# A change to a kernel

A Trainium2 kernel in raw Bass. Each change is traced through the code before it is run; then its result is given, and at the end why.

## The inputs

From the reference program:

~~~python
D_MODEL = 1024
BATCH = 1
SEQ = 512
DEPTH = 2
POOL_WIDTH = D_MODEL // 4
FOURIER_WIDTH = D_MODEL // 4
ATTN_WIDTH = D_MODEL // 2
POOL_WINDOWS = (2, 4, 8, 16)
N_POOL_GROUPS = len(POOL_WINDOWS)
POOL_GROUP_DIM = POOL_WIDTH // N_POOL_GROUPS
N_FOURIER_GROUPS = 4
FOURIER_GROUP_DIM = FOURIER_WIDTH // N_FOURIER_GROUPS
ATTN_HEADS = 4
ATTN_HEAD_DIM = ATTN_WIDTH // (2 * ATTN_HEADS)
ATTN_V_DIM = 2 * ATTN_HEAD_DIM
Q_BLOCK = 128
D_FF = 2816
IN_COLS = POOL_WIDTH + FOURIER_WIDTH + 3 * ATTN_WIDTH
NORM_EPS = 1e-6
HEAD_DIM = 64
N_HEADS_MOBA = 6
N_HEADS_DIL = 6
N_HEADS_MEM = 4
D_MOBA = N_HEADS_MOBA * HEAD_DIM
D_DIL = N_HEADS_DIL * HEAD_DIM
D_MEM = N_HEADS_MEM * HEAD_DIM
D_MIX = D_MOBA + D_DIL + D_MEM
D_IN = 4 * D_MOBA + 4 * D_DIL + 2 * D_MEM
N_MEM = 256
MOBA_BLOCK = 256
MOBA_TOPK = 3
MOBA_Q_CHUNK = 32
DIL_PATTERNS = ((128, 1), (512, 4), (2048, 16))
ROPE_THETA = 10000.0
EPS = 1e-6
_drawn_inputs = setup_inputs
def setup_inputs(seed=0):
    out = dict(first_inputs(seed))
    for name, value in second_inputs(seed + 1).items():
        if name != "x":
            out[name + "_2"] = value
    return out
def setup_inputs(seed=0):
    import zlib
    import numpy as np
    out = dict(_drawn_inputs(seed))
    spreads = {}
    factors = {'mem_2': 2.718, 'norm_g_2': 8.0, 'mem_norm_g_2': 8.0, 'qk_g_2': 8.0}
    for name, (base, spread) in spreads.items():
        noise = np.random.default_rng([zlib.crc32(name.encode()), seed]).standard_normal(out[name].shape)
        drawn = base * np.exp(spread * noise) if base else spread * noise
        out[name] = __import__('jax').numpy.asarray(drawn.astype(out[name].dtype))
    for name, factor in factors.items():
        out[name] = (out[name] * factor).astype(out[name].dtype)
    return out
~~~

## The kernel

This version passes the check below. Parts that the changes do not touch are left out, as marked.

~~~python
from contextlib import ExitStack
import math
import numpy as np
import concourse.bass as bass
from concourse import mybir
F32 = mybir.dt.float32
F32R = mybir.dt.float32r
ALU = mybir.AluOpType
ACT = mybir.ActivationFunctionType
AX_X = mybir.AxisListType.X
P = 128
D = 1024
T = 512
KB = D // P
TB = T // P
LAYERS = 2
FF = 2816
FB = FF // P
PANEL = 2048
LO_PARTS = 4
EPS = 1e-6
MASKED = -1e30
UP_PANELS = FB
DOWN_PANELS = FB // 2
FFN_PANELS = UP_PANELS + DOWN_PANELS
MIX_PANELS = 12
OUT_PANELS = 4
LAYER1_PANELS = 2 * FFN_PANELS + MIX_PANELS + OUT_PANELS
GROUPS = 8
LAYER2_PANELS = 2 * GROUPS + OUT_PANELS
BASE2 = LAYERS * LAYER1_PANELS
ALL_PANELS = BASE2 + LAYERS * LAYER2_PANELS
SPARE_PANELS = 2
DOWN_ORDER = [4, 5, 6, 7, 0, 1, 2, 3]
DONE_ORDER = [0, 1, 4, 6, 7, 5, 2, 3]
WARM = 6
X_PAIRS = [0, 4, 6, 2]
SUM_BANK = 4
MEAN_BLOCK = 3
HEADS1 = 4
UNITS1 = HEADS1 * TB
SLOPES = [2.0 ** (-8.0 * (i + 1) / HEADS1) for i in range(HEADS1)]
PAD = 8
WINDOWS = (2, 4, 8, 16)
TOE = 2 * T - P
G_FFN1, G_MIX, G_FFN2, G_POOL, G_HEAD, G_KEEP, G_LAM, NV1 = 0, 8, 16, 24, 26, 30, 31, 32
G_NORM, G_MEM, G_QK, NV2 = 0, 8, 16, 32
C_ID, C_MEAN, C_HALF, C_HEAD = range(4)
NC = 4 * P + 1
MIX_ORDER = (
    [("a", c, 0) for c in range(2)]
    + [("f", c, 1 if c else None) for c in range(2)]
    + [("q", c, 2 + c // 2 if c % 2 else None) for c in range(4)]
    + [("fc", t, 4 if t == 3 else None) for t in range(4)]
    + [("k", c, 5 + c // 2 if c % 2 else None) for c in range(4)]
    + [("v", t, 8 if t == 3 else None) for t in range(4)]
    + [("yf", c, 10 if c else None) for c in range(2)]
    + [("pool", c, None) for c in range(2)]
    + [("four", c, 11 if c else None) for c in range(2)]
)
BEFORE1 = 20
MIX_UNITS = [(kind, c, i % 4 if i < BEFORE1 else 2 + c, ends) for i, (kind, c, ends) in enumerate(MIX_ORDER)]
MEAN_STEPS = {UNITS1 - 4: 0, UNITS1 - 2: 1, UNITS1 + 1: 2, UNITS1 + 5: 3}
MEAN_BANKS = (2, 3, 2, 3)
FILL_STEPS = {5: 20, 7: 21, 8: 22, 9: 23, 10: 24, 11: 25}
NORM_STEPS = {UNITS1 + 1: 0, UNITS1 + 2: 1, UNITS1 + 4: 2, UNITS1 + 7: 3}
WHOLE = ("q", "k", "v")
NORMED = ("a", "f")
NU = len(MIX_UNITS)
NORMED_BEFORE = [sum(u[0] in NORMED for u in MIX_UNITS[:i]) for i in range(NU + 1)]
SPLIT_BEFORE = [sum(u[0] not in WHOLE for u in MIX_UNITS[:i]) for i in range(NU + 1)]
READY_BEFORE = [sum(u[3] is None for u in MIX_UNITS[:i]) for i in range(NU + 1)]
READY1 = READY_BEFORE[NU]
STEPS = 8
MEM_UNITS = 2 * TB
GROUP_PAIRS = GROUPS - 2
UNITS2 = MEM_UNITS + GROUP_PAIRS * TB
class Stage:
    def __init__(self, l, gi, branch):
        self.l, self.gi, self.branch = l, gi, branch
        self.memory = branch is None
        self.last = gi == GROUPS - 1
        if self.memory:
            self.every, self.widths = 1, [256] * MEM_UNITS
            self.u0, self.outs0 = UNITS2 * l, GROUPS * l
        else:
            self.every, self.widths = 2, [P * (b + 1) for b in range(TB)]
            self.u0 = UNITS2 * l + MEM_UNITS + TB * (gi - 2)
            self.outs0 = GROUPS * l + gi
LAG_ATT = 1
LAG_TR = 2
LAG_OUT = 3
LAG_Y = 4
Y_ORDER = [6, 7, 0, 1, 2, 3, 4, 5]
def lagged(here, before, s, lag):
    i = s - lag
    stage = here if i >= 0 else before
    i %= STEPS
    if stage is None or s - lag >= STEPS or i % stage.every:
        return None
    return stage, i // stage.every
def ends_group(u):
    return u % TB == TB - 1
def run_stages(l, step, producer, last=None, tail=None):
    before = None
    for gi in range(1, GROUPS):
        here = Stage(l, gi, None if gi == 1 else (gi - 2) // 3)
        produce = producer(l, gi) if gi + 1 < GROUPS else last
        for s in range(STEPS):
            step(here, before, s, produce)
        before = here
    for s in range(LAG_Y):
        step(None, before, s, tail)
def shape_constants():
    i = np.arange(P)
    consts = np.zeros((P, NC), np.float64)
    consts[:, C_ID * P:(C_ID + 1) * P] = np.eye(P)
    consts[:, C_MEAN * P:(C_MEAN + 1) * P] = 1.0 / D
    consts[:, C_HALF * P:(C_HALF + 1) * P] = (i[:, None] // 64 == i[None] // 64) / 64.0
    consts[:, C_HEAD * P:(C_HEAD + 1) * P] = 1.0 / P
    consts[:, NC - 1] = EPS
    lag = i[:, None] + (T - P) - np.arange(TOE)[None]
    dist = np.abs(lag)
    causal = np.where(lag >= 0, 0.0, MASKED)
    count = ((lag <= 128).astype(int) + (lag % 4 == 0) + (lag % 16 == 0)) * (lag >= 0)
    dilated = np.where(count > 0, np.log(np.maximum(count, 1)), MASKED)
    t = np.arange(T)
    recip = np.zeros((P, 2, T))
    for g, w in enumerate(WINDOWS):
        cnt = np.minimum(t + w - 1 - w // 2 + 1, T) - np.maximum(t - w // 2, 0)
        recip[64 * (g % 2):64 * (g % 2) + 64, g // 2] = 1.0 / cnt
    inv = (10000.0 ** (-np.arange(32, dtype=np.float32) / np.float32(32))).astype(np.float32)
    ang = (t.astype(np.float32)[:, None] * inv[None]).astype(np.float32).astype(np.float64)
    sign = np.where(i % 64 < 32, -1.0, 1.0)[:, None]
    rope = np.stack([np.cos(ang).T[i % 32], sign * np.sin(ang).T[i % 32]], 1)
    c64 = 2 * np.pi * np.outer(np.arange(64), np.arange(64)) / 64
    chan = np.zeros((P, 2, P))
    for g in range(2):
        s = slice(64 * g, 64 * g + 64)
        chan[s, 0, s] = np.cos(c64) / 8
        chan[s, 1, s] = np.sin(c64) / 8
    cs = 2 * np.pi * (np.outer(t, t) % T) / T
    seq = np.stack([np.cos(cs), -np.sin(cs)]) / math.sqrt(T)
    seq = seq.reshape(2, TB, P, T).transpose(0, 2, 1, 3).reshape(2, P, PANEL)
    f = np.float32
    return {
        "consts": consts.astype(f), "dist": dist.astype(f),
        "masks": np.stack([-causal, -dilated], 1).reshape(P, 2 * TOE).astype(f),
        "recip": recip.reshape(P, 2 * T).astype(f), "rope": rope.reshape(P, 2 * T).astype(f),
        "chan": chan.reshape(P, 2 * P).astype(f), "seq": seq.astype(f),
    }
def build(nc, x, mem, stream, vecs, consts, dist, masks, recip, rope, out):
    ctx = ExitStack()
    with ctx:
        def sb(name, shape, dt=F32, stack=ctx):
            return stack.enter_context(nc.sbuf_tensor(name, shape, dt))
        def sem(name):
            return ctx.enter_context(nc.semaphore(name))
        ffn = ExitStack()
        hid_hi = sb("hid_hi", [P, FB, T], F32R, ffn)
        hid_lo = sb("hid_lo", [P, FB, T], F32R, ffn)
        ffn.close()
        first = ExitStack()
        sb("first_hid", [P, FB * T + 14 * T], F32, first)
        mem_sb = sb("mem_sb", [P, TB, T], F32, first)
        mem_sqs = sb("mem_sqs", [P, TB, T], F32, first)
        first.close()
        mix = ExitStack()
        q_sb = sb("q_sb", [P, HEADS1, T], F32, mix)
        k_sb = sb("k_sb", [P, HEADS1, T], F32, mix)
        v_sb = sb("v_sb", [P, TB, 512], F32, mix)
        fc_hi = sb("fc_hi", [P, TB, 512], F32R, mix)
        fc_lo = sb("fc_lo", [P, TB, 512], F32R, mix)
        f_hi = sb("f_hi", [P, 2, T], F32R, mix)
        f_lo = sb("f_lo", [P, 2, T], F32R, mix)
        m_hi = sb("m_hi", [P, 2, T], F32R, mix)
        m_lo = sb("m_lo", [P, 2, T], F32R, mix)
        bias = sb("bias", [P, 2, TOE], F32, mix)
        dist_sb = sb("dist_sb", [P, TOE], F32, mix)
        prob1 = sb("prob1", [P, 2, 2, T], F32, mix)
        pool = ExitStack()
        rec_sb = sb("rec_sb", [P, 2, T], F32, pool)
        apad = sb("apad", [P, 2, T + 2 * PAD], F32, pool)
        win = sb("win", [P, 2, T + 2 * PAD], F32, pool)
        pool.close()
        att1 = sb("att1", [P, 2, T], F32, mix)
        at_sb = sb("at_sb", [P, TB, T], F32, mix)
        mix.close()
        two = ExitStack()
        memn = sb("memn", [P, KB, 256], F32, two)
        vp = sb("vp", [P, TB, 2, P], F32, two)
        rope_sb = sb("rope_sb", [P, 2, T], F32, two)
# ... lines 193 to 245 left out
        def const(i):
            return cst[:, i * P:(i + 1) * P]
        ps = ctx.enter_context(nc.psum_tensor("ps", [P, 8, 512], F32))
# ... lines 249 to 339 left out
            def turn(l, gi, j):
                rot = 12 * l + 2 * (gi - 2) + j
                sp.wait_ge(xs_ready, rot + 1)
                if rot:
                    sp.wait_ge(hn_rot, rot)
                for i in range(4):
                    o, n = 32 * i, 32 * (i ^ 1)
                    sp.dma_start(hraw[o:o + 32, 1, :], xs[n:n + 32, j, :]).then_inc(turned, 16)
# ... lines 348 to 359 left out
        def _(gp):
            with gp.Fori(0, (ALL_PANELS + SPARE_PANELS) // 2) as i:
                for s in range(2):
                    for part in range(LO_PARTS):
                        if part % 2 == 0:
                            gp.wait_ge(hi_split, 4 * i + 2 * s + part // 2 + 1)
                        c = slice(PANEL // LO_PARTS * part, PANEL // LO_PARTS * (part + 1))
                        gp.tensor_tensor(w_lo[:, s, c], raw[:, s, c], w_hi[:, s, c].bitcast(F32),
                                         ALU.subtract).then_inc(lo_split, 1)
        @block.tensor
        def _(pe):
            def three(dst, l_hi, l_lo, r_hi, r_lo, first, last):
                pe.matmul(dst, l_hi, r_hi, start=first, stop=False)
                pe.matmul(dst, l_hi, r_lo, start=False, stop=False)
                return pe.matmul(dst, l_lo, r_hi, start=False, stop=last)
            def panel(p):
                pe.wait_ge(lo_split, LO_PARTS * (p + 1))
            def part(p, q):
                pe.wait_ge(lo_split, LO_PARTS * p + q + 1)
            def first_panel(n, p, s):
                part(p, 0)
                pe.wait_ge(x_ready, 8 * n + 2)
                w = [t[:, s, :].rearrange("p (k g n) -> p k g n", k=KB, g=2) for t in (w_hi, w_lo)]
                for i, k in enumerate(DONE_ORDER):
                    if i in (2, 3):
                        part(p, i)
                    pe.wait_ge(h_ready, 8 * n + i + 1)
                    for g in range(2):
                        mm = three(ps[:, g, :], w[0][:, k, g, :], w[1][:, k, g, :],
                                   h_hi[:, k, :], h_lo[:, k, :], i == 0, i == KB - 1)
                mm.then_inc(panel_done, 1)
            def square_mean(n):
                pe.wait_ge(square_sum, n + 1)
                pe.matmul(ps[:, SUM_BANK, :], const(C_MEAN), sq[:, 0, :], start=True, stop=True).then_inc(mean_ready, 1)
            def up(p, c, s, n=None):
                panel(p)
                w = [t[:, s, :].rearrange("p (k g n) -> p k g n", k=KB, g=2) for t in (w_hi, w_lo)]
                for k in range(KB):
                    if n is not None and k == MEAN_BLOCK:
                        if n == 0:
                            pe.wait_ge(in_cst, 16)
                        square_mean(n)
                    for g in range(2):
                        mm = three(ps[:, 2 * (c % 2) + g, :], w[0][:, k, g, :], w[1][:, k, g, :],
                                   h_hi[:, k, :], h_lo[:, k, :], k == 0, k == KB - 1)
                mm.then_inc(panel_done, 1)
# ... lines 406 to 421 left out
                def two_up(i):
                    for c in range(2):
                        pe.wait_ge(gate_up_out, FB * F + 2 * i + c - 1)
                        up(p0 + 2 * i + c, c, (odd + c) % 2)
# ... lines 426 to 454 left out
            def project(j, g, s, k, i):
                w = [t[:, s, :].rearrange("p (k g n) -> p k g n", k=KB, g=2) for t in (w_hi, w_lo)]
                return three(ps[:, DONE_ORDER[2 * j + g], :], w[0][:, i, g, :], w[1][:, i, g, :],
                             h_hi[:, k, :], h_lo[:, k, :], i == 0, i == KB - 1)
            def mixer1(l, n, p0):
                lo0 = NU * l
                def finish(i, mm):
                    mm.then_inc(unit_ready if MIX_UNITS[i][3] is None else panel_done, 1)
                def free_bank(i):
                    pe.wait_ge(unit_lo, lo0 + i - 3)
                def feature_major(i, j):
                    w = [t[:, (j + 1) % 2, :].rearrange("p (k g n) -> p k g n", k=KB, g=2) for t in (w_hi, w_lo)]
                    for g in range(2):
                        if i + g >= 4:
                            free_bank(i + g)
                        for k in range(KB):
                            if g == 0 and k % 2 == 0:
                                part(p0 + j, k // 2)
                            mm = three(ps[:, MIX_UNITS[i + g][2], :], w[0][:, k, g, :], w[1][:, k, g, :],
                                       h_hi[:, k, :], h_lo[:, k, :], k == 0, k == KB - 1)
                        finish(i + g, mm)
                    return i + 2
# ... lines 477 to 513 left out
                def yf(p, e, c, ts):
                    w = [t[:, e, :].rearrange("p (t n) -> p t n", t=TB) for t in (w_hi, w_lo)]
                    s = slice(256 * c + P * e, 256 * c + P * e + P)
                    for t in ts:
                        if c == 0:
                            part(p, t)
                        mm = three(ps[:, 2 + c, :], fc_hi[:, t, s], fc_lo[:, t, s],
                                   w[0][:, t, :], w[1][:, t, :], e == 0 and t == 0, e == 1 and t == TB - 1)
                    return mm
# ... lines 523 to 555 left out
                            panel(p0 + MIX_PANELS + 1)
                            for g in range(2):
                                if g:
                                    pe.wait_ge(s_oms, HEADS1 * (l + 1))
                                for k in range(KB - 1):
                                    project(1, g, 0, k, k)
                    if s in FILL_STEPS:
                        finish(FILL_STEPS[s], mm)
                pe.wait_ge(unit_lo, lo0 + BEFORE1)
                u0 = UNITS1 * l
                for s in range(UNITS1 + 6):
                    if s < UNITS1:
                        h, b = units1[s]
                        for j in range(2):
                            if s >= 1:
                                pe.wait_ge(s_max, 2 * (u0 + s) + j - 1)
                            r, c = slice(64 * j, 64 * j + 64), slice(P * b, P * b + P)
                            mm = pe.matmul(ps[:, j, :], q_sb[r, h, c], k_sb[r, h, :], start=True, stop=True)
                            mm.then_inc(s_scores, 1)
                    if 3 <= s <= UNITS1 + 2:
                        u = s - 3
                        pe.wait_ge(s_att, u0 + u + 1)
                        if u >= 2:
                            pe.wait_ge(s_thi, u0 + u - 1)
                        for kb in range(TB):
                            mm = pe.transpose(ps[:, 4 + u % 2, P * kb:P * kb + P],
                                              att1[:, u % 2, P * kb:P * kb + P], const(C_ID))
                        mm.then_inc(s_tr, 1)
                    if s >= 5 and (s - 5) % 2 == 1 and s - 5 < UNITS1:
                        h, b = units1[s - 5]
                        pe.wait_ge(s_thi, u0 + s - 4)
                        if h >= 2 and b == 1:
                            pe.wait_ge(s_osq, HEADS1 * l + h - 1)
                            pe.wait_ge(s_oraw, (HEADS1 - 1) * l + h - 1)
                        q = slice(P * (b - 1), P * (b + 1))
                        for kb in range(TB):
                            c = slice(P * h, P * h + P)
                            mm = pe.matmul(ps[:, 6 + h % 2, q], v_sb[:, kb, c], at_sb[:, kb, q],
                                           start=kb == 0, stop=kb == TB - 1)
                        mm.then_inc(s_o, 1)
                    if s in MEAN_STEPS:
                        h = MEAN_STEPS[s]
                        pe.wait_ge(s_osq, HEADS1 * l + h + 1)
                        if h < 2:
                            pe.wait_ge(unit_lo, lo0 + NU - 1 + h)
                        if h >= 2:
                            pe.wait_ge(s_oms, HEADS1 * l + h - 1)
                        pe.matmul(ps[:, MEAN_BANKS[h], :], const(C_HEAD), sq[:, h % 2, :],
                                  start=True, stop=True).then_inc(s_osum, 1)
                    fill(s)
                project_out(p0 + MIX_PANELS, 1, lambda k: pe.wait_ge(s_y, HEADS1 * l + k - 3),
                            begun=(KB - 1, KB - 1, 0, 0), frees=True)
            def chunk_slices(s):
                return [t[:, s, :].rearrange("p (k g n) -> p k g n", k=KB, g=2) for t in (w_hi, w_lo)]
            def mem_chunk(c, p, act_hi, act_lo, width):
                w = chunk_slices(c // 2)
                for k in range(KB):
                    if c % 2 == 0 and k % 2 == 0:
                        part(p + c // 2, k // 2)
                    mm = three(ps[:, c, 0:width], w[0][:, k, c % 2, :], w[1][:, k, c % 2, :],
                               act_hi[:, k, :], act_lo[:, k, :], k == 0, k == KB - 1)
                mm.then_inc(panel_done if c % 2 else chunk_ready, 1)
            def head_mean(G, j, width):
                pe.wait_ge(hn_in, 2 * G + j + 1)
                pe.matmul(ps[:, 5 + 2 * j, 0:width], const(C_HALF), sq[:, j, 0:width],
                          start=True, stop=True).then_inc(hn_mm, 1)
            def scores(stage, u):
                b, w = u % TB, slice(0, stage.widths[u])
                c = slice(P * b, P * b + P)
                for h in range(2):
                    r = slice(64 * h, 64 * h + 64)
                    if stage.memory:
                        q, k = mq[r, u // TB, c], km[r, u // TB, w]
                    else:
                        q, k = qk[r, 0, c], qk[r, 1, w]
                    mm = pe.matmul(ps[:, h, w], q, k, start=True, stop=True)
                return mm
            def outputs(stage, u):
                kbs = 2 if stage.memory else TB
                for kb in range(kbs):
                    for h in range(2):
                        r = slice(64 * h, 64 * h + 64)
                        if stage.memory:
                            c, v = slice(0, T), vm[:, kb, u // TB, h, r]
                        else:
                            c, v = slice(P * kb, T), vp[:, kb, h, r]
                        mm = pe.matmul(ps[r, 5, c], v, pt[:, h, kb, c], start=kb == 0, stop=kb == kbs - 1)
                return mm
            def attention_step(here, before, s, produce):
                unit = lagged(here, before, s, 0)
                if unit:
                    stage, u = unit
                    if s == 0 and not here.memory:
                        pe.wait_ge(hn_out, GROUPS * here.l + here.gi + 1)
                    if u and stage.memory:
                        pe.wait_ge(t_exp, stage.u0 + u)
                    elif not stage.memory:
                        pe.wait_ge(t_exp if u == 0 and before.memory else t_max, stage.u0 + u)
                    scores(stage, u).then_inc(t_scores, 1)
                unit = lagged(here, before, s, LAG_OUT)
                if unit and ends_group(unit[1]):
                    stage, u = unit
                    pe.wait_ge(t_thi, stage.u0 + u + 1)
                    if not stage.memory:
                        pe.wait_ge(v_thi, 7 * stage.l + stage.gi)
                    elif u >= TB:
                        pe.wait_ge(t_y, stage.outs0 + 1)
                    outputs(stage, u).then_inc(t_o, 1)
                unit = lagged(here, before, s, LAG_TR)
                if unit:
                    stage, u = unit
                    pe.wait_ge(t_att, stage.u0 + u + 1)
                    if not stage.memory:
                        pe.wait_ge(t_thi, stage.u0 + u)
                    elif u >= 2:
                        pe.wait_ge(t_thi, stage.u0 + u - 1)
                    for h in range(2):
                        for kb in range(stage.widths[u] // P):
                            if stage.memory:
                                n = 256 * h + P * kb
                                dst, src = ps[:, 2 + u % 2, n:n + P], att2[:, h, 256 * (u % 2) + P * kb:256 * (u % 2) + P * kb + P]
                            else:
                                dst, src = ps[:, 2 + h, P * kb:P * kb + P], att2[:, h, P * kb:P * kb + P]
                            mm = pe.transpose(dst, src, const(C_ID))
                    mm.then_inc(t_tr, 1)
                if produce:
                    produce(s)
                if here and not here.memory and s == 3:
                    pe.wait_ge(v_in, 7 * here.l + here.gi)
                    pe.wait_ge(t_y, GROUPS * here.l + here.gi)
                    for tb in range(TB):
                        mm = pe.transpose(ps[:, 5, P * tb:P * tb + P],
                                          hraw[:, 0, P * tb:P * tb + P], const(C_ID))
                    mm.then_inc(v_tr, 1)
            def pieces(p, c, bank, ks):
                w = chunk_slices(p % 2)
                for k in ks:
                    if c == 0 and k % 2 == 0:
                        part(p, k // 2)
                    mm = three(ps[:, bank, :], w[0][:, k, c, :], w[1][:, k, c, :],
                               h_hi[:, k, :], h_lo[:, k, :], k == 0, k == KB - 1)
                if KB - 1 in ks:
                    mm.then_inc(panel_done if c else chunk_ready, 1)
            def producer(l, gi):
                base = BASE2 + LAYER2_PANELS * l
                G = GROUPS * l + gi + 1
                p_gv = base + 2 * (gi + 1) + 1
                p_qk = base + 2 * (gi + 2)
                more = gi + 2 < GROUPS
                halves = [range(KB // 2), range(KB // 2, KB)]
                quarters = [range(KB // 4 * i, KB // 4 * (i + 1)) for i in range(4)]
                def mean(j):
                    pe.wait_ge(hn_lo, 12 * l + 2 * (gi - 1) + j + 1)
                    pe.matmul(ps[:, 7, :], half_r[:], sq_hi[:, j, :], start=True, stop=False)
                    pe.matmul(ps[:, 7, :], half_r[:], sq_lo[:, j, :], start=False, stop=True).then_inc(hn_mm, 1)
                def step(s):
                    if gi == 1 and s == 0:
                        pieces(p_gv - 1, 1, 4, range(KB))
                    if s == 0 and not more:
                        pe.wait_ge(hn_in, 2 * G + 1)
                    if s == 2:
                        pe.wait_ge(hn_in, 2 * G + 2)
                    if not more:
                        pieces(p_gv, s // 4, (6, 4)[s // 4], quarters[s % 4])
                    elif s < 4:
                        pieces(p_gv, s // 2, (7, 4)[s // 2], halves[s % 2])
                    else:
                        if s == 6:
                            pe.wait_ge(v_in, 7 * l + gi + 1)
                        pieces(p_qk, s // 2 - 2, (6, 4)[s // 2 - 2], halves[s % 2])
                    if s == 2:
                        if more:
                            pe.wait_ge(gate_raw, 7 * l + gi + 1)
                        mean(0)
                    if s == 3:
                        pe.wait_ge(hn_ms, 2 * G + 1)
                        mean(1)
                return step
            def stack2(l):
                n = 3 * LAYERS + l
                p0 = BASE2 + LAYER2_PANELS * l
                g0 = GROUPS * l
                pe.wait_ge(memh_ready, 8 * (l + 1))
                for c in range(4):
                    pe.wait_ge(x_ready, 8 * n + DONE_ORDER.index(c) + 1)
                    mem_chunk(c, p0, mh_hi, mh_lo, 256)
                for j in range(2):
                    head_mean(g0, j, 256)
                pe.wait_ge(h_ready, 8 * n + KB)
                mem_chunk(0, p0 + 2, h_hi, h_lo, T)
                pe.wait_ge(square_sum, n + 1)
                mm = pe.matmul(ps[:, 6, :], const(C_MEAN), y[:, 0, :], start=True, stop=True)
                if l == 0:
                    mm = pe.matmul(ps[:, 4, :], const(C_MEAN), prob2[:, 1, :], start=True, stop=True)
                mm.then_inc(mean_ready, 1)
                mem_chunk(1, p0 + 2, h_hi, h_lo, T)
                pe.wait_ge(hn_ms, 2 * g0 + 2)
                head_mean(g0 + 1, 0, T)
                pe.wait_ge(v_in, 7 * l + 1)
                mem_chunk(2, p0 + 2, h_hi, h_lo, T)
                head_mean(g0 + 1, 1, T)
# ... lines 757 to 766 left out
                def tail(s):
                    if s > 3:
                        return
                    g = s // 2
                    if s == 0:
                        pe.wait_ge(t_max, UNITS2 * (l + 1))
                    for i in range(4) if s % 2 == 0 else range(4, KB - 1):
                        part(p0 + 2 * GROUPS, i // 2)
                        pe.wait_ge(y_ready, 8 * l + i + 1)
                        project(0, g, 0, Y_ORDER[i], i)
                def beside_last(s):
                    if s >= 2:
                        part(p0 + 2 * GROUPS + 1, s // 2 - 1)
                        pe.wait_ge(y_ready, 8 * l + s - 1)
                        for g in range(2):
                            project(1, g, 1, Y_ORDER[s - 2], s - 2)
# ... lines 783 to 800 left out
        def _(act):
            def split_half(s, half):
                c = slice(PANEL // 2 * half, PANEL // 2 * (half + 1))
                act.activation(w_hi[:, s, c], raw[:, s, c], ACT.Copy).then_inc(hi_split, 1)
            def split(p, s):
                act.wait_ge(raw_ready[s], 8 * (p - s) + 16)
                for half in range(2):
                    split_half(s, half)
            def split_after(p, s):
                act.wait_ge(panel_done, p + 1)
                split(p + 2, s)
            def guesses(src, width, done):
                w = slice(0, width)
                act.activation(guess[:, 0, w], src, ACT.Abs_reciprocal_sqrt, bias=eps)
                act.activation(ms[:, 0, w], src, ACT.Identity, bias=eps)
                act.drain()
                act.activation(newt[:, 0, w], guess[:, 0, w], ACT.Square).then_inc(done, 1)
            def pair_guesses(width):
                w = slice(0, width)
                act.activation(guess[:, :, w], ms[:, :, w], ACT.Abs_reciprocal_sqrt)
                act.drain()
                act.activation(newt[:, :, w], guess[:, :, w], ACT.Square).then_inc(hn_guess, 1)
            def gain1(l, at):
                return v1_all[:, NV1 * l + at:NV1 * l + at + KB]
            def gained(n, gain, last_panel=None, odd=0, h_used=False, begin=False, first_up=None):
                def square(i):
                    slot = (sq[:, 0, :], sq[:, 1, :], hraw[:, 0, :], hraw[:, 1, :],
                            ps[:, 4, :], ps[:, 6, :], ps[:, 7, :], ps[:, 5, :])[i]
                    act.activation(slot, x_sb[:, DONE_ORDER[i], :], ACT.Square).then_inc(square_ready, 1)
                def high(i):
                    m = DONE_ORDER[i]
                    act.activation(h_hi[:, m, :], x_sb[:, m, :], ACT.Copy,
                                   scale=gain[:, m:m + 1]).then_inc(h_hi_ready, 1)
# ... lines 834 to 837 left out
                for i in range(KB):
# ... lines 839 to 844 left out
                    if begin and i == 0:
                        split_half(0, 1)
                    if i < 4 and not h_used:
                        square(i)
                if begin:
# ... lines 850 to 853 left out
                    act.drain()
                if last_panel is not None:
                    split_after(last_panel, odd)
                for i in range(KB - 2 if h_used else 4, KB):
                    square(i)
                if begin:
                    act.wait_ge(in_cst, 16)
                if first_up is not None:
                    split_after(first_up, first_up % 2)
                act.wait_ge(mean_ready, n + 1)
                guesses(ps[:, SUM_BANK, :], T, guess_ready)
            def gained2(n, gain, last_panel, h_used):
                def square(i):
                    act.activation(y[:, i, :], x_sb[:, DONE_ORDER[i], :], ACT.Square).then_inc(square_ready, 1)
                def high(i):
                    m = DONE_ORDER[i]
                    act.activation(h_hi[:, m, :], x_sb[:, m, :], ACT.Copy,
                                   scale=gain[:, m:m + 1]).then_inc(h_hi_ready, 1)
                for i in range(KB - 2):
                    act.wait_ge(x_ready, 8 * n + i + 1)
                    if not h_used:
                        high(i)
                    square(i)
# ... lines 877 to 883 left out
                def two_silu(i, begun=0):
                    for e in range(2):
                        if e >= begun:
                            split_after(p0 + 2 * i + e, (odd + e) % 2)
                        act.wait_ge(gate_in, FB * F + 2 * i + e + 1)
                        act.activation(hraw[:, e, :], hraw[:, e, :], ACT.Silu).then_inc(silu_ready, 1)
# ... lines 890 to 909 left out
            def mixer1(l, p0):
                act.dma_start(dist_sb[:], dist).then_inc(in_mix, 16)
                act.dma_start(rec_sb[:].rearrange("p a n -> p (a n)"), recip).then_inc(in_mix, 16)
                def unit_high(i):
                    kind, c, bank, ends = MIX_UNITS[i]
                    if kind in NORMED:
                        act.wait_ge(unit_in, NORMED_BEFORE[NU] * l + NORMED_BEFORE[i + 1])
                    elif ends is None:
                        act.wait_ge(unit_ready, READY1 * l + READY_BEFORE[i + 1])
                    else:
# ... lines 920 to 932 left out
                for i in range(BEFORE1):
                    kind, c, bank, ends = MIX_UNITS[i]
                    if (kind, c) == ("v", 0):
                        split_after(p0 + 7, 0)
                    if ends is not None and (kind, c) != ("a", 1):
                        split_after(p0 + ends, (ends + 1) % 2)
                    if kind not in WHOLE:
                        unit_high(i)
                def head_bias(h):
                    if h >= 2:
                        act.wait_ge(s_max, 2 * (UNITS1 * l + TB * (h - 1)))
                    act.activation(bias[:, h % 2, :], dist_sb[:], ACT.Copy, scale=SLOPES[h]).then_inc(bias_ready, 1)
                def head_mean(h):
                    act.wait_ge(s_osum, HEADS1 * l + h + 1)
                    if h >= 2:
                        act.wait_ge(s_y, HEADS1 * l + h - 1)
                    act.activation(ms[:, h % 2, :], ps[:, MEAN_BANKS[h], :], ACT.Identity, bias=eps).then_inc(s_oms, 1)
                def head_guess(h):
                    act.drain()
                    act.activation(guess[:, h % 2, :], ms[:, h % 2, :], ACT.Abs_reciprocal_sqrt)
                    act.drain()
                    act.activation(newt[:, h % 2, :], guess[:, h % 2, :], ACT.Square).then_inc(s_oguess, 1)
# ... lines 955 to 958 left out
                for s in range(UNITS1 + 7):
# ... lines 960 to 996 left out
                    if s - 1 in FILL_STEPS:
                        ends = MIX_UNITS[FILL_STEPS[s - 1]][3]
                        if ends is not None:
                            split_after(p0 + ends, (ends + 1) % 2)
                    if s == 4:
# ... lines 1002 to 1004 left out
            def head_norm_in(j, bank, width, gain):
                w = slice(0, width)
                g = v2_all[:, bass.ds(gain, 1)]
                act.activation(xs[:, j, w], ps[:, bank, w], ACT.Copy, scale=g)
                act.activation(sq[:, j, w], ps[:, bank, w], ACT.Square).then_inc(hn_in, 1)
            def mean_square(i, j, bank, width):
                w = slice(0, width)
                act.wait_ge(hn_mm, i + 1)
                act.activation(ms[:, j, w], ps[:, bank, w], ACT.Identity, bias=eps).then_inc(hn_ms, 1)
            def query_out(l, gi):
                G = GROUPS * l + gi
                act.wait_ge(chunk_ready, 2 * G + 1)
                act.activation(sq[:, 0, :], ps[:, 6, :], ACT.Square)
                act.wait_ge(hn_out, G)
                act.activation(xs[:, 0, :], ps[:, 6, :], ACT.Copy,
                               scale=v2_all[:, bass.ds(NV2 * l + G_QK + 2 * gi, 1)]).then_inc(xs_ready, 1)
                act.activation(sq_hi[:, 0, :], ps[:, 6, :], ACT.Square).then_inc(hn_in, 1)
            def key_out(l, gi):
                p = BASE2 + LAYER2_PANELS * l + 2 * gi
                act.wait_ge(panel_done, p + 1)
                act.activation(xs[:, 1, :], ps[:, 4, :], ACT.Copy,
                               scale=v2_all[:, bass.ds(NV2 * l + G_QK + 2 * gi + 1, 1)]).then_inc(xs_ready, 1)
                act.activation(sq[:, 1, :], ps[:, 4, :], ACT.Square)
                act.activation(sq_hi[:, 1, :], ps[:, 4, :], ACT.Square).then_inc(hn_in, 1)
                split(p + 2, 0)
            def second_split(l, gi):
                p = BASE2 + LAYER2_PANELS * l + 2 * gi + 1
                act.wait_ge(panel_done, p + 1)
                split(p + 2, 1)
            def attention_step(here, before, s, produce):
                if here and here.memory and s == 3:
                    act.wait_ge(gate_raw, 7 * here.l + 1)
                    act.activation(y[:, 6:8, :], y[:, 6:8, :], ACT.Silu).then_inc(g_in, 1)
                unit = lagged(here, before, s, LAG_TR)
                if unit:
                    stage, u = unit
                    b, kbs = u % TB, stage.widths[u] // P
                    act.wait_ge(t_tr, stage.u0 + u + 1)
                    if b == 0 and (u or not stage.memory):
                        act.wait_ge(t_o, stage.outs0 + u // TB)
                    if stage.memory:
                        src = ps[:, 2 + u % 2, :].rearrange("p (h k n) -> p h k n", h=2, k=2)
                    else:
                        src = ps[:, 2:4, 0:P * kbs].rearrange("p h (k n) -> p h k n", k=kbs)
                    act.activation(pt[:, :, 0:kbs, P * b:P * b + P], src, ACT.Copy).then_inc(t_thi, 1)
                unit = lagged(here, before, s, LAG_ATT)
                if unit and not unit[0].memory:
                    stage, u = unit
                    w = slice(0, stage.widths[u])
                    act.wait_ge(t_rsum, GROUP_PAIRS * TB * stage.l + TB * (stage.gi - 2) + u + 1)
# ... lines 1055 to 1057 left out
                    ins.then_inc(t_att, 1)
                unit = lagged(here, before, s, 0)
                if unit:
                    stage, u = unit
                    act.wait_ge(t_max, stage.u0 + u + 1)
                    for h in range(2):
                        if stage.memory:
                            w, src = slice(256 * (u % 2), 256 * (u % 2) + 256), ps[:, h, 0:256]
                        else:
                            w = slice(0, stage.widths[u])
                            src = prob2[:, h, w]
                        ins = act.activation(prob2[:, h, w], src, ACT.Exp, scale=1.0 if stage.memory else -1.0,
                                             bias=nmx[:, u % 2, h:h + 1],
                                             accum_out=ssum[:, u % 2, h:h + 1])
                    ins.then_inc(t_exp, 1)
                if here and not here.last and s == 0:
                    key_out(here.l, here.gi + 1)
                if here and here.last and s == 0:
                    second_split(here.l, here.gi)
                if here and not here.memory and s == 4:
                    act.wait_ge(v_tr, 7 * here.l + here.gi)
                    for h in range(2):
# ... lines 1080 to 1083 left out
                if here and here.gi + 2 < GROUPS and s == 3:
                    second_split(here.l, here.gi + 1)
                if here and s == 4 and not here.last:
                    act.wait_ge(hn_ms, 2 * (GROUPS * here.l + here.gi + 1) + 2)
                    pair_guesses(T)
                if here and s == 5 and not here.last:
                    act.wait_ge(gate_raw, 7 * here.l + here.gi + 1)
                    gate = y[:, here.gi - 1, :]
# ... lines 1092 to 1094 left out
            def producer(l, gi):
                return None
# ... lines 1097 to 1143 left out
            def load_memory():
                act.dma_start(memn[:].rearrange("p k n -> p (k n)"), mem).then_inc(in_two, 16)
# ... lines 1146 to 1164 left out
        def _(dve):
            rstd = guess[:, 0, :]
            def newton(width, slots=1, first=0):
                at = (slice(None), slice(first, first + slots), slice(0, width))
                dve.scalar_tensor_tensor(out=newt[at], in0=ms[at], scalar=0.5, in1=newt[at], op0=ALU.mult, op1=ALU.mult)
                dve.drain()
                dve.scalar_tensor_tensor(out=guess[at], in0=newt[at], scalar=1.5, in1=guess[at],
                                         op0=ALU.subtract, op1=ALU.mult, reverse0=True)
                dve.drain()
            def remainder(dst, src, hi):
                return dve.tensor_tensor(dst, src, hi.bitcast(F32), ALU.subtract)
            def low(n, i, gain):
                m = DONE_ORDER[i]
                dve.wait_ge(h_hi_ready, 8 * n + i + 1)
                dve.scalar_tensor_tensor(out=h_lo[:, m, :], in0=x_sb[:, m, :], scalar=gain[:, m:m + 1],
                                         in1=h_hi[:, m, :].bitcast(F32), op0=ALU.mult,
                                         op1=ALU.subtract).then_inc(h_ready, 1)
            def add_squares(n):
                dve.wait_ge(square_ready, 8 * n + KB)
                dve.tensor_tensor(sq[:], ps[:, 4:6, :], sq[:], ALU.add)
                dve.tensor_tensor(ps[:, 6:8, :], ps[:, 6:8, :], hraw[:], ALU.add)
                dve.drain()
                dve.tensor_tensor(sq[:, 0, :], ps[:, 6, :], sq[:, 0, :], ALU.add)
                dve.tensor_tensor(ps[:, 7, :], ps[:, 7, :], sq[:, 1, :], ALU.add)
                dve.drain()
                dve.tensor_tensor(sq[:, 0, :], ps[:, 7, :], sq[:, 0, :], ALU.add).then_inc(square_sum, 1)
            def add_squares2(n, weighted):
                def add(out, i, acc, w):
                    if w is None:
                        return dve.tensor_tensor(out, y[:, i, :], acc, ALU.add)
                    return dve.scalar_tensor_tensor(out=out, in0=y[:, i, :], scalar=w, in1=acc,
                                                    op0=ALU.mult, op1=ALU.add)
# ... lines 1197 to 1209 left out
            def update(done, scale, n=None, gain=None, lag=1):
                for i in range(KB + lag):
                    if i < KB:
                        m = DONE_ORDER[i]
                        dve.wait_ge(*done(i))
                        dve.scalar_tensor_tensor(out=x_sb[:, m, :], in0=ps[:, m, :], scalar=scale, in1=x_sb[:, m, :],
                                                 op0=ALU.mult, op1=ALU.add).then_inc(x_ready, 1)
                    if n is not None and 0 <= i - lag < KB:
                        low(n, i - lag, gain)
                if n is not None and n < 3 * LAYERS:
                    add_squares(n)
            def feed_forward(n, F, p0, o0, next_n, next_gain):
# ... lines 1222 to 1266 left out
            def project_out(p0, o0, next_n=None, next_gain=None, lag=KB):
                update(lambda i: (panel_done, p0 + i // 2 + 1) if i % 2 else (out_ready, o0 + i // 2 + 1),
                       1.0, next_n, next_gain, lag)
# ... lines 1270 to 1296 left out
            def mixer1(l, n, p0):
# ... lines 1298 to 1303 left out
                def unit_done(i):
                    kind, c, bank, ends = MIX_UNITS[i]
                    if ends is None:
                        dve.wait_ge(unit_ready, READY1 * l + READY_BEFORE[i + 1])
                    else:
                        dve.wait_ge(panel_done, p0 + ends + 1)
                def unit_whole(i):
                    kind, c, bank, ends = MIX_UNITS[i]
                    src = ps[:, bank, :]
                    unit_done(i)
                    if kind == "v":
                        ins = dve.tensor_scalar(v_sb[:, c, :], src, tok_rstd[:, c:c + 1], None, ALU.mult)
                    else:
                        ins = dve.scalar_tensor_tensor(out=(q_sb if kind == "q" else k_sb)[:, c, :], in0=src,
                                                       scalar=-0.125 if kind == "q" else 1.0,
                                                       in1=rstd, op0=ALU.mult, op1=ALU.mult)
                    ins.then_inc(unit_lo, 1)
# ... lines 1321 to 1400 left out
            def head_root(G, width):
                dve.wait_ge(hn_guess, G + 1)
                newton(width, 2)
            def head_norm(width, scales, dst):
                w = slice(0, width)
                for j in range(2):
                    ins = dve.scalar_tensor_tensor(out=dst[:, j, w], in0=xs[:, j, w], scalar=scales[j],
                                                   in1=guess[:, j, w], op0=ALU.mult, op1=ALU.mult)
                ins.then_inc(hn_out, 1)
            def attention_step(here, before, s, produce):
                unit = lagged(here, before, s, 0)
                if unit:
                    stage, u = unit
                    b, w = u % TB, slice(0, stage.widths[u])
                    dve.wait_ge(t_scores, stage.u0 + u + 1)
                    if stage.memory:
                        dve.tensor_reduce(mx[:, u % 2, :], ps[:, 0:2, w], AX_X, ALU.max)
                        dve.drain()
                        dve.tensor_scalar(nmx[:, u % 2, :], mx[:, u % 2, :], -1.0, None, ALU.mult).then_inc(t_max, 1)
                    else:
                        dve.wait_ge(t_att, stage.u0 + u - (u == 0 and before.memory))
                        dve.memset(tick[:], 0.0)
                        for h in range(2):
# ... lines 1424 to 1426 left out
                        ins.then_inc(t_max, 1)
                if here and here.memory and s == 0:
                    dve.wait_ge(panel_done, BASE2 + LAYER2_PANELS * here.l + 4)
                    for c in range(2):
                        ins = dve.tensor_tensor(y[:, 6 + c, :], ps[:, 2 + c, :], scale2[:], ALU.mult)
                    ins.then_inc(gate_raw, 1)
                if here and s == 4 and not here.last:
                    G = GROUPS * here.l + here.gi + 1
                    head_ms(2 * G + 1, 1, 7)
                if here and s == 6 and not here.last:
                    head_norm(T, (-0.125, 1.0), qk)
                unit = lagged(here, before, s, LAG_ATT)
                if unit:
                    stage, u = unit
                    o = 256 * (u % 2) if stage.memory else 0
                    w = slice(o, o + stage.widths[u])
                    dve.wait_ge(t_exp, stage.u0 + u + 1)
                    if stage.memory and u >= 2:
                        dve.wait_ge(t_tr, stage.u0 + u - 1)
                    ins = dve.reciprocal(rsum[:, u % 2, :], ssum[:, u % 2, :])
                    if stage.memory:
                        dve.drain()
                        for h in range(2):
                            ins = dve.tensor_scalar(att2[:, h, w], prob2[:, h, w], rsum[:, u % 2, h:h + 1], None, ALU.mult)
                        ins.then_inc(t_att, 1)
                    else:
                        ins.then_inc(t_rsum, 1)
                unit = lagged(here, before, s, LAG_Y)
                if unit and ends_group(unit[1]):
                    stage, u = unit
                    c = 6 + u // TB if stage.memory else stage.gi - 2
                    dve.wait_ge(t_o, stage.outs0 + u // TB + 1)
                    dve.tensor_tensor(y[:, c, :], y[:, c, :], ps[:, 5, :], ALU.mult).then_inc(t_y, 1)
# ... lines 1460 to 1465 left out
            def head_ms(i, j, bank):
                dve.wait_ge(hn_mm, i + 1)
                dve.tensor_tensor(ms[:, j, :], ps[:, bank, :], eps2[:], ALU.add).then_inc(hn_ms, 1)
            def producer(l, gi):
                G = GROUPS * l + gi + 1
                p_gv = BASE2 + LAYER2_PANELS * l + 2 * (gi + 1) + 1
                more = gi + 2 < GROUPS
                def rotate(j):
                    dve.wait_ge(turned, 64 * (12 * l + 2 * (gi - 1) + j + 1))
                    dve.tensor_tensor(xs[:, j, :], xs[:, j, :], rope_sb[:, 0, :], ALU.mult)
                    dve.tensor_tensor(hraw[:, 1, :], hraw[:, 1, :], rope_sb[:, 1, :], ALU.mult)
                    dve.drain()
                    dve.tensor_tensor(xs[:, j, :], xs[:, j, :], hraw[:, 1, :], ALU.add).then_inc(hn_rot, 1)
                def square_low(j):
                    dve.wait_ge(hn_in, 2 * G + j + 1)
                    remainder(sq_lo[:, j, :], sq[:, j, :], sq_hi[:, j, :]).then_inc(hn_lo, 1)
# ... lines 1482 to 1500 left out
            def memory_norm(l):
                for k in range(KB):
                    g = v2_all[:, bass.ds(NV2 * l + G_MEM + k, 1)]
                    dve.tensor_scalar(mh_hi[:, k, :], memn[:, k, :], g, None, ALU.mult)
                    dve.drain()
                    dve.scalar_tensor_tensor(out=mh_lo[:, k, :], in0=memn[:, k, :], scalar=g,
                                             in1=mh_hi[:, k, :].bitcast(F32), op0=ALU.mult,
                                             op1=ALU.subtract).then_inc(memh_ready, 1)
# ... lines 1509 to 1543 left out
                def split_y(i):
                    k = Y_ORDER[i]
                    dve.drain()
                    if i == 0:
                        dve.wait_ge(panel_done, p0 + 2 * GROUPS)
                    dve.tensor_copy(h_hi[:, k, :], y[:, k, :])
                    dve.drain()
                    remainder(h_lo[:, k, :], y[:, k, :], h_hi[:, k, :]).then_inc(y_ready, 1)
                def beside_last(s):
                    if s >= 1:
                        split_y(s - 1)
# ... lines 1555 to 1598 left out
def blocks(w, cols):
    r, n = w.shape
    return w.reshape(r // P, P, n // cols, cols).transpose(2, 1, 0, 3).reshape(n // cols, P, -1)
# ... lines 1602 to 1604 left out
    def put(panels):
        nonlocal at
        out[at:at + len(panels), :, :panels.shape[2]] = panels
        at += len(panels)
    def feed_forward(gate, up, down):
        both = np.stack([gate.reshape(D, FB, P), up.reshape(D, FB, P)], 2).reshape(D, 2 * FF)
        put(blocks(both, 2 * P))
        put(down.reshape(DOWN_PANELS, 2, P, D).transpose(0, 2, 1, 3).reshape(DOWN_PANELS, P, PANEL))
    def out_blocks(w):
        put(blocks(w.reshape(D, KB, P)[:, DONE_ORDER].reshape(D, D), 2 * P))
# ... lines 1615 to 1641 left out
def columns(v):
    return v.reshape(-1, P).T
def kernel(**inputs):
# ... lines 1645 to 1669 left out
    args = [nc.dram_tensor(f"in_{k}", a.shape, mybir.dt.from_np(a.dtype), kind="ExternalInput").ap()
            for k, a in arrays.items()]
    args.append(nc.dram_tensor("out_x", (P, KB, T), F32, kind="ExternalOutput").ap())
# ... lines 1673 to 1678 left out
~~~

## The check

Each version is built for the chip and then run in the instruction-level simulator with its race detector on. The run must end, and the outputs must be finite and agree with the reference within bounds. A version can fail by a data race, a semaphore race, a deadlock, NaN or inf, wrong values, a read of memory that it has not written, or a refusal by the build. The simulator fills memory that was never written with NaN and refuses most reads of bytes that still belong to an earlier tile.

## Change 1, to the kernel above

~~~diff
--- before.py
+++ after.py
@@ -89,7 +89,7 @@
             self.outs0 = GROUPS * l + gi
 LAG_ATT = 1
 LAG_TR = 2
-LAG_OUT = 3
+LAG_OUT = 4
 LAG_Y = 4
 Y_ORDER = [6, 7, 0, 1, 2, 3, 4, 5]
 def lagged(here, before, s, lag):
~~~

### Trace

1. The diff has one hunk. `LAG_OUT` goes from 3 to 4, while `LAG_ATT`, `LAG_TR` and `LAG_Y` keep 1, 2 and 4. The printed use is in the PE `attention_step`: `unit = lagged(here, before, s, LAG_OUT)`. It places `outputs(stage, u).then_inc(t_o, 1)`, which reads `pt` with `vm` or `vp` and writes PSUM bank 5. The waits beside it are on `t_thi`, `v_thi` and `t_y`. No shape or buffer changes.

2. New positions follow from `i = s - lag`, with `i % stage.every` equal to 0. Pair stages have `every` 2, so u=3 sits at i=6. Its outputs move from step 1 to step 2 of the next stage. The memory stage has `every` 1. Its u=3 moves from step 6 to step 7 of the same stage, and its u=7 from step 2 to step 3 of stage gi=2.

3. Are outputs lost at the end? `run_stages` ends with `for s in range(LAG_Y): step(None, before, s, tail)`, so s=0..3. For gi=7 u=3, s-4=-2 gives i=6 at s=2. The call is still made, once per group, so `t_o` still totals 2+6=8 a layer.

4. Pair to pair: PE at s=2 issues scores for u=1 after `t_max` of u=0 (DVE, s=0), then the outputs, then the transposes of u=0. The outputs need `t_thi` of the previous u=3, which ACT gives at s=0. ACT at s=2 wants `t_tr` of u=0, then `t_o` for the previous group; both come from PE s=2. DVE at s=2 first takes `t_scores` of u=1, given before the outputs, then waits `t_o` at `LAG_Y`. No cycle stands on the printed lines.

5. Can bank 5 be overwritten in pair stages? The v transposes at s=3 wait `t_y, GROUPS * here.l + here.gi`, and DVE raises that only after reading bank 5. ACT rewrites `vp` at s=4 after `v_tr`. Ordering holds there.

6. Memory to gi=2: ACT at s=2 handles u=0 and waits `t_o, stage.outs0 + 0`, which is 2 for l=0. PE gives the second increment at s=3. Between them PE runs the transposes of u=0 and `produce(2)`; at s=3 a pair stage has no scores. The printed waits of `produce(2)` are on earlier ACT and DVE work, though part of the DVE producer is left out. No closed cycle is shown here.

7. Inside the memory stage, l=0, gi=1: `u0` = 0, `outs0` = 0, and the widths are eight of 256. The first output is u=3, now at PE s=7. ACT `LAG_TR` gives u=4 at s=6, with b=0 and u nonzero. So `if b == 0 and (u or not stage.memory): act.wait_ge(t_o, stage.outs0 + u // TB)` waits for `t_o >= 1`. In ACT's program this precedes the lag-0 block of the same step, which does Exp of u=6 and raises `t_exp` to 7.

8. What does PE need before its first `t_o`? At s=7 its first block has u=7: `if u and stage.memory: pe.wait_ge(t_exp, stage.u0 + u)`, so `t_exp >= 7`. Only then does it reach the outputs of u=3. `t_exp` counts one per unit, so 7 needs Exp of u=0..6.

9. The values meet head on. ACT after s=5 has done Exp of u=0..5, so `t_exp` is 6. ACT at s=6 passes `t_tr >= 5` (PE transposes of u=4 at s=6) and stops at `t_o >= 1`. PE finishes s=6, then stops at `t_exp >= 7`, with `t_o` still 0. PE waits for an Exp behind ACT's wait, and ACT waits for outputs behind PE's wait.

10. Could reordering break it? The Trainium skill states that ScalarE's queue is strict FIFO and that TensorE only pulls weight loads ahead while matmuls keep program order. A sequencer blocked on a wait does not pass it. With lag 3 the outputs came at s=6, behind only `t_exp >= 6`, which ACT's s=5 supplies; that is the margin lost.

11. Weighing: the cycle in steps 7 to 9 is certain on every schedule and rests on printed lines, at the first memory stage of layer 0 in the second block. No race is met before it. DVE then starves on `t_exp`. The forecast is a deadlock between PE and ACT.

Verdict before the run: it deadlocks (chance of passing: 2 in 100).

### Result

The version deadlocked.

~~~text
DeadlockException: Deadlock detected!
simulate(): machine quiescent with 44 timeline(s) still parked — deadlock:
  core 0 I-115: parked on SemWait { wait: SyncWait { sync_type: semaphore, id: 165, ant_name: Some("xs_ready"), wait_mode: sem_ge_imm, wait_value: Some(3), wait_reg: None }, receive_overhead_ns: 0 }
  core 0 I-12435: parked on SemWait { wait: SyncWait { sync_type: semaphore, id: 174, ant_name: Some("t_scores"), wait_mode: sem_ge_imm, wait_value: Some(8), wait_reg: None }, receive_overhead_ns: 7 }
  core 0 I-339: parked on SemWait { wait: SyncWait { sync_type: semaphore, id: 110, ant_name: Some("hi_split"), wait_mode: sem_ge_reg, wait_value: None, wait_reg: Some("Pool_tmp_336") }, receive_overhead_ns: 35 }
[cut]
~~~

## Trying a fix

Steps 7 to 9 found this fault. The printed `t_scores` wait for 8 is DVE's for u=7, behind PE's unprinted `t_exp` wait; `xs_ready` 3 and `hi_split` starve downstream; the rest is cut. The repair issues u=3's outputs before u=7's scores wait, keeping `LAG_OUT = 4`.

~~~diff
--- before.py
+++ after.py
@@ -643,4 +643,13 @@
                 return mm
             def attention_step(here, before, s, produce):
+                unit = lagged(here, before, s, LAG_OUT)
+                if unit and ends_group(unit[1]):
+                    stage, u = unit
+                    pe.wait_ge(t_thi, stage.u0 + u + 1)
+                    if not stage.memory:
+                        pe.wait_ge(v_thi, 7 * stage.l + stage.gi)
+                    elif u >= TB:
+                        pe.wait_ge(t_y, stage.outs0 + 1)
+                    outputs(stage, u).then_inc(t_o, 1)
                 unit = lagged(here, before, s, 0)
                 if unit:
@@ -653,13 +662,4 @@
                         pe.wait_ge(t_exp if u == 0 and before.memory else t_max, stage.u0 + u)
                     scores(stage, u).then_inc(t_scores, 1)
-                unit = lagged(here, before, s, LAG_OUT)
-                if unit and ends_group(unit[1]):
-                    stage, u = unit
-                    pe.wait_ge(t_thi, stage.u0 + u + 1)
-                    if not stage.memory:
-                        pe.wait_ge(v_thi, 7 * stage.l + stage.gi)
-                    elif u >= TB:
-                        pe.wait_ge(t_y, stage.outs0 + 1)
-                    outputs(stage, u).then_inc(t_o, 1)
                 unit = lagged(here, before, s, LAG_TR)
                 if unit:
~~~

At s=7 PE needs only `t_thi >= 4`, which ACT gives at s=5, so `t_o` reaches 1 and ACT's s=6 goes on to `t_exp` 7. Counts and operands stay. The main risk is gi=2: the outputs of u=7 come at s=3, behind `produce(2)`, whose `hn_lo` and `gate_raw` come from DVE lines left out. If DVE raises them only at s=3, a second cycle shows; s=2 is likelier. Chance of passing: 77 in 100.

The patched version passed the check.

The run confirms that the cycle is gone and that the gi=2 order, which the forecast doubted, completes at lag 4; at step 3 of gi=2 in layer 0, DVE waits for `t_exp` at 10, which ACT gives only after `t_o` at 2, so the `hn_lo` and `gate_raw` that `produce(2)` needs must be raised before that wait. The exact step stands in left-out lines. The patch cures the fault with `LAG_OUT = 4` whole. It gives up scores issued ahead of outputs within a PE step. The patched version was not run on a chip.

## Why change 1 failed

The deciding rule is in the code: a wait in one engine's program holds back each increment behind it, so two engines deadlock when each needs an increment that stands behind the other's wait. Before the change, the one-step-earlier outputs protected these lines, as PE reached them on Exps that ACT had already done. The Trainium skill says ScalarE's queue is strict FIFO and matmuls keep program order, so a chip would likely hang as well (not run).

The trace in hindsight. The forecast was right, by the right cause; steps 7 to 9 decided it.

A detail of step 11 is false: it has DVE starve on `t_exp`. DVE at step 7 first waits for `t_scores` at 8, and its wait for `t_exp` at 7 stands later in that step, so it is never reached.

Step 6 rested partly on the left-out DVE producer. The patched version keeps lag 4 in both stage kinds, and its pass shows that the pair schedule of steps 4 and 5 and the memory-to-gi=2 order of step 6 can run at that lag, with the outputs placed ahead of the scores within each PE step.

To carry over. When a lag that places one engine's work in a software pipeline grows, check for every stage kind which wait now precedes the moved increment, and whether the consumer's wait for it precedes what that engine needs.
